# A change to a kernel

A Trainium2 kernel in Tile for eight cores. Each change is traced through the code before it is run; then its result is given, and at the end why.

## The inputs

From the reference program:

~~~python
D_MODEL = 1024
BATCH = 1
SEQ = 512
DEPTH = 1
CHUNK = 64
GMLP_BLOCK = 128
GMLP_WIDTH = D_MODEL
GMLP_GROUPS = 8
GMLP_GROUP_DIM = GMLP_WIDTH // GMLP_GROUPS
MLSTM_HEADS = 4
MLSTM_HEAD_DIM = 256
MLSTM_WIDTH = MLSTM_HEADS * MLSTM_HEAD_DIM
CONV_K = 4
FFN_DIM = 4 * D_MODEL
EPS = 1e-6
OFF_U = 0
OFF_V = OFF_U + GMLP_WIDTH
OFF_Q = OFF_V + GMLP_WIDTH
OFF_K = OFF_Q + MLSTM_WIDTH
OFF_MV = OFF_K + MLSTM_WIDTH
OFF_O = OFF_MV + MLSTM_WIDTH
OFF_I = OFF_O + MLSTM_WIDTH
OFF_F = OFF_I + MLSTM_HEADS
OFF_GA = OFF_F + MLSTM_HEADS
OFF_GB = OFF_GA + D_MODEL
IN_COLS = OFF_GB + D_MODEL
kernel_name = "hybrid_gmlp_mlstm_adaln_block"
_first_inputs = setup_float32
_narrow_inputs = setup_float32
~~~

The reference program's inputs, by name, type and shape, before any split over the cores:

~~~text
x: bfloat16 [1, 512, 1024]
c: bfloat16 [1, 1024]
w_ada: bfloat16 [1, 1024, 6144]
b_ada: bfloat16 [1, 6144]
norm1_g: bfloat16 [1, 1024]
w_in: bfloat16 [1, 1024, 8200]
conv_w: bfloat16 [1, 4, 2048]
conv_b: bfloat16 [1, 2048]
mlstm_gate_b: bfloat16 [1, 2, 4]
gmlp_ln_g: bfloat16 [1, 1024]
gmlp_ln_b: bfloat16 [1, 1024]
gmlp_ws: bfloat16 [1, 8, 128, 128]
gmlp_bs: bfloat16 [1, 8, 128]
mlstm_hn_g: bfloat16 [1, 1024]
w_out: bfloat16 [1, 1024, 1024]
norm2_g: bfloat16 [1, 1024]
w_ff1: bfloat16 [1, 1024, 4096]
w_ff2: bfloat16 [1, 4096, 1024]
final_g: bfloat16 [1024]
~~~

## The kernel

This version passes the check below.

~~~python
import math
import numpy as np
import concourse.bass as bass
from concourse import mybir
from concourse.libnrt import (
    TRN2_NUM_CORES_PER_NODE,
    PhysicalAddress,
    get_dma_mask_from_physical,
    logical_to_physical_core_id,
)
AF = mybir.ActivationFunctionType
OP = mybir.AluOpType
AX = mybir.AxisListType
BF = mybir.dt.bfloat16
F32 = mybir.dt.float32
G8 = [list(range(8))]
EPS = 1e-6
NODE = TRN2_NUM_CORES_PER_NODE
def input_shard_spec():
    ax = ("core_a", "core_b", "hbm")
    return {
        "x": (None, ax, None),
        "c": (None, ax),
        "w_ada": (None, ax, None),
        "gmlp_ln_g": (None, ax),
        "gmlp_ln_b": (None, ax),
        "mlstm_hn_g": (None, ax),
        "norm2_g": (None, ax),
        "final_g": (ax,),
        "gmlp_ws": (None, ax, None, None),
        "gmlp_bs": (None, ax, None),
        "w_out": (None, None, ax),
        "w_ff1": (None, None, ax),
        "w_ff2": (None, None, ax),
    }
def kernel(tc, ins, outs):
    nc = tc.nc
    ET = mybir.EngineType
    with (
        tc.sbuf_pool(name="sb", bufs=1) as sb,
        tc.psum_pool(name="ps", bufs=6) as psp,
        tc.psum_pool(name="psl", bufs=1) as psl,
        tc.manual_schedule(engines={ET.PE, ET.Activation, ET.DVE, ET.Pool, ET.SP}),
    ):
        emit(tc, nc, sb, psp, psl, ins, outs[0])
def emit(tc, nc, sb, psp, psl, ins, out):
    V_, S_, P_, G_ = nc.vector, nc.scalar, nc.tensor, nc.gpsimd
    def tile(shape, dt, name):
        return sb.tile(shape, dt, name=name)
    def psf():
        return psp.tile([128, 512], F32, name="pf", tag="ps")
    def psb():
        return psp.tile([128, 1024], BF, name="pb", tag="ps")
    post, lanes, link = [], [], {}
    def spread(*pairs):
        sem = lanes.pop(0)
        inc = 0
        for d, s in pairs:
            inc += post[0].remote_dma_broadcast_einops(d, s, remote_sem=sem, repeat="R p f -> S p R f")
        return sem, inc, [d for d, _ in pairs]
    def scatter(dst, src):
        sem = lanes.pop(0)
        inc = post[0].remote_dma_broadcast_einops(dst, src, remote_sem=sem, rearrange="R p S f -> S p R f")
        return sem, inc, [dst]
    def pair_send(dst, src):
        sem = lanes.pop(0)
        for arm in tc.SwitchCoreId([mybir.EngineType.Pool], n=4 * NODE):
            r = arm.logical % 8
            peer = arm.logical - r + (r ^ 1)
            phys = logical_to_physical_core_id(peer % NODE, arm.node_id_4, trn_type="TRN2")
            pa = PhysicalAddress.from_phys(phys)
            mask = get_dma_mask_from_physical(arm.pa.phys, phys)
            post[0].remote_dma(dst, src, remote_sem=sem, pid=pa.pnc, routing_id=pa.rid, dma_engine_mask=mask)
            n = bin(mask).count("1")
        return sem, n, [dst]
    def arrive(*key):
        sem, inc, outs_ = link.pop(key)
        post[0].wait_inc(sem, inc, acquire=outs_)
    def after(inst, prev):
        tc.add_manual_dep(inst.ins, prev.ins.name, mybir.DependencyInfo(mybir.DependencyClass.Sync, mybir.DependencyReason.DATA), reason="pace loads")
    tab = np.zeros((8, 20), np.float32)
    for r in range(8):
        tab[r, r] = 1.0
        tab[r, 8 + r // 2] = 1.0
        tab[r, 12 + (r // 2) * 2] = 0.5
        tab[r, 12 + (r // 2) * 2 + 1] = 0.5
    dtab = nc.inline_tensor(tab, name="seltab")
    crow = tile([1, 128], BF, "crow")
    pk1 = tile([48, 128], BF, "pk1")
    pkn = tile([8, 128], BF, "pkn")
    pk3 = tile([4, 128], BF, "pk3")
    gb8 = tile([128, 8], BF, "gb8")
    wsn = tile([128, 128], BF, "wsn")
    brow = tile([1, 128], BF, "brow")
    bsrow = tile([1, 128], BF, "bsrow")
    xt = tile([64, 1024], BF, "xt")
    dma, adma, gdma = nc.sync.dma_start, nc.scalar.dma_start, nc.gpsimd.dma_start
    nhalf = tile([128, 4], F32, "nhalf")
    V_.memset(nhalf[:], -0.5)
    dummy = tile([128, 4], F32, "dummy")
    def preload(func):
        S_.activation(dummy[:], nhalf[:], func, scale=-1.0)
    mod1 = tile([128, 8, 16], F32, "mod1")
    xg = [tile([128, 8, 256], BF, f"xg{h}") for h in range(2)]
    xoT = tile([128, 8, 64], BF, "xoT")
    other = [tile([128, 2, 256], BF, f"other{c}") for c in range(2)]
    sta = [tile([128, 8, 8], F32, f"sta{c}") for c in range(2)]
    mod2 = tile([128, 8, 32], F32, "mod2")
    mgall = [tile([128, 8, 256], BF, f"ma{c}") for c in range(2)]
    hall = [tile([128, 8, 256], BF, f"hall{c}") for c in range(2)]
    hsall = [tile([128, 8, 2], F32, f"hsall{c}") for c in range(2)]
    gfa = [[tile([128, 8, 256], BF, f"gfa{c}{f}") for f in range(4)] for c in range(2)]
    oa = {b: tile([128, 8, 128], BF, f"oa{b}") for b in (2, 3)}
    osa = {b: tile([128, 8, 1], F32, f"osa{b}") for b in (2, 3)}
    oa01 = tile([128, 8, 256], BF, "oa01")
    osa01 = tile([128, 8, 2], F32, "osa01")
    landing = [mod1, xoT, mod2, oa01, osa01] + xg + other + sta + mgall + hall + hsall + gfa[0] + gfa[1] + [d[b] for d in (oa, osa) for b in (2, 3)]
    whole = tc.collective(replica_groups=G8, shared_outs=[x[:] for x in landing], sems=23)
    cc = whole.__enter__()
    lanes.extend(cc.sems)
    post.append(cc)
    xos = tile([128, 8, 64], BF, "xos")
    preload(AF.Tanh)
    dma(out=xt[:], in_=ins["x"][0])
    wada1 = tile([128, 2048], BF, "wada1")
    dma(out=wada1[:], in_=ins["w_ada"][0][:, 0:2048])
    pid = nc.sync.partition_id()
    adma(out=crow[:], in_=ins["c"][:, :])
    adma(out=pk1[:], in_=ins["b_ada"][0].rearrange("(k p) -> k p", p=128))
    win_v = ins["w_in"][0].rearrange("(k p) n -> p k n", p=128)
    sel = tile([128, 20], F32, "sel")
    pkc = tile([10, 128], BF, "pkc")
    wg8 = tile([128, 8, 8], BF, "wg8")
    wcol = {}
    def colw(nm, off):
        w = tile([128, 8, 128], BF, f"w_{nm}")
        wcol[nm] = w
        return w[:], win_v[:, :, bass.ds(pid * 128 + off, 128)]
    wqo, wqi = colw("q", 2048)
    dma(out=wqo, in_=wqi)
    wko, wki = colw("k", 3072)
    adma(out=wg8[:], in_=win_v[:, :, 6144:6152])
    dma(out=sel[:], in_=dtab[bass.ds(pid, 1), :].to_broadcast([128, 20]))
    dma(out=pkc[0:8, :], in_=ins["conv_w"][0].rearrange("j (a n) -> j a n", a=2)[:, :, bass.ds(pid * 128, 128)])
    dma(out=pkc[8:10, :], in_=ins["conv_b"][0].rearrange("(a n) -> a n", a=2)[:, bass.ds(pid * 128, 128)])
    dma(out=wko[:, 0:4, :], in_=wki[:, 0:4, :])
    identf = tile([128, 128], F32, "identf")
    G_.memset(identf[:], 1.0)
    G_.affine_select(out=identf[:], in_=identf[:], compare_op=OP.is_equal, fill=0.0, base=0, pattern=[[-1, 128]], channel_multiplier=1)
    gdma(out=pkn[:], in_=ins["norm1_g"][0].rearrange("(k p) -> k p", p=128))
    gdma(out=gb8[:], in_=ins["mlstm_gate_b"][:, :, :].rearrange("a b c -> a (b c)").to_broadcast([128, 8]))
    triu = tile([128, 128], F32, "triu")
    G_.memset(triu[:], 1.0)
    G_.affine_select(out=triu[:], in_=triu[:], compare_op=OP.is_ge, fill=0.0, base=0, pattern=[[1, 128]], channel_multiplier=-1)
    maskb = tile([128, 128], F32, "maskb")
    G_.memset(maskb[:], 0.0)
    G_.affine_select(out=maskb[:], in_=maskb[:], compare_op=OP.is_ge, fill=1e30, base=0, pattern=[[1, 128]], channel_multiplier=-1)
    zerob = tile([128, 512], BF, "zerob")
    V_.memset(zerob[:], 0.0)
    ident = tile([128, 128], BF, "ident")
    V_.tensor_copy(ident[:], identf[:])
    zeros = tile([128, 512], F32, "zeros")
    V_.memset(zeros[:], 0.0)
    onesf = tile([128, 128], F32, "onesf")
    V_.memset(onesf[:], 1.0)
    onesb = tile([128, 1], BF, "onesb")
    V_.memset(onesb[:], 1.0)
    epsc = tile([128, 1], F32, "epsc")
    V_.memset(epsc[:], EPS)
    halfc = tile([128, 1], F32, "halfc")
    V_.memset(halfc[:], 0.5)
    onesr = tile([1, 128], BF, "onesr")
    V_.memset(onesr[:], 1.0)
    ln64 = tile([128, 1], F32, "ln64")
    V_.memset(ln64[:], math.log(64.0))
    halo = tile([128, 2, 515], BF, "halo")
    V_.memset(halo[:, :, 0:3], 0.0)
    epsD = [tile([128, 4], F32, f"epsD{c}") for c in range(2)]
    for c in range(2):
        V_.memset(epsD[c][:], EPS)
    spx = tile([128, 4], F32, "spx")
    V_.memset(spx[:, 0:1], 0.0)
    selw = tile([128, 8, 8], F32, "selw")
    V_.memset(selw[:, 0:4, :], 0.125)
    pw = psl.tile([128, 512], F32, name="pw")
    pnum = psl.tile([128, 512], F32, name="pnum")
    used = [192]
    def misc(n):
        a = used[0]
        used[0] += n
        return pw[:, a:a + n]
    def warm(n, w=192):
        for _ in range(n):
            P_.matmul(pnum[:, 0:w], zerob[:, 0:128], zerob[:, 0:w], start=True, stop=True)
    pp = misc(67)
    P_.matmul(pp[:, 0:1], crow[:, :], ident[0:1, 0:1], start=True, stop=True)
    cf = tile([128, 1], F32, "cf")
    ct = tile([128, 1], F32, "ct")
    cact = tile([128, 1], BF, "cact")
    ssq = tile([64, 2], F32, "ssq")
    rst = tile([64, 1], F32, "rst")
    junk = tile([64, 512], BF, "junk")
    junk2 = tile([64, 512], BF, "junk2")
    xs = tile([64, 1024], BF, "xs")
    xst = [tile([128, 256], BF, f"xst{h}") for h in range(2)]
    pxT = psb()
    v1 = tile([128, 56], F32, "v1")
    vC = tile([128, 10], F32, "vC")
    cbh = tile([128, 2], F32, "cbh")
    m1s = tile([128, 16], F32, "m1s")
    m1 = tile([128, 16], F32, "m1")
    A1 = tile([128, 8], F32, "A1")
    xn = [tile([128, 512], BF, f"xn{k}") for k in range(8)]
    order = [0, 1, 3, 2, 4, 5, 7, 6]
    def xn_h(h):
        for k in order[4 * h:4 * h + 4]:
            src = xg[h][:, :, (k % 4) * 64:(k % 4) * 64 + 64]
            dst = xn[k][:].rearrange("p (r t) -> p r t", t=64)
            if k in (3, 7):
                S_.activation(dst, src, AF.Identity, bias=m1[:, k:k + 1], scale=A1[:, k:k + 1])
            else:
                V_.tensor_scalar(dst, src, A1[:, k:k + 1], m1[:, k:k + 1], op0=OP.mult, op1=OP.add)
    def proj(nm, p_, js=range(8)):
        s = slice(0, 512)
        for j in js:
            k = order[j]
            P_.matmul(p_[:, s], wcol[nm][:, k, :], xn[k][:, s], start=(j == 0), stop=(j == 7))
    sqh = tile([128, 4], F32, "sqh")
    def halves(b, i):
        dsq(junk2[:, 0:512], xt[b][:, 0:512], sqh[:, i:i + 1])
        S_.activation(junk[:, 0:512], xt[b][:, 512:1024], AF.Square, accum_out=sqh[:, i + 1:i + 2])
    def halves_add(b, i):
        V_.tensor_tensor(ssq[:, b:b + 1], sqh[:, i:i + 1], sqh[:, i + 1:i + 2], op=OP.add)
    V_.scalar_tensor_tensor(junk2[:], in0=xt[:, 0:512], scalar=1.0, in1=xt[:, 0:512], op0=OP.mult, op1=OP.mult, accum_out=ssq[:, 0:1])
    S_.activation(ct[:], pp[:, 0:1], AF.Tanh, scale=0.5)
    S_.activation(junk[:], xt[:, 512:1024], AF.Square, accum_out=ssq[:, 1:2])
    V_.tensor_scalar(cf[:], pp[:, 0:1], 0.5, None, op0=OP.mult)
    V_.tensor_scalar(rst[:], ssq[:, 0:1], ssq[:, 1:2], 1024 * EPS, op0=OP.add, op1=OP.add)
    G_.tensor_tensor(rst[:], rst[:], nhalf[0:64, 0:1], op=OP.pow)
    V_.scalar_tensor_tensor(cact[:], in0=ct[:], scalar=1.0, in1=cf[:], op0=OP.add, op1=OP.mult)
    V_.tensor_scalar(xs[:], xt[:], rst[:, 0:1], 32.0, op0=OP.mult, op1=OP.mult)
    preload(AF.Softplus)
    pm = misc(16)
    warm(9)
    for j in range(16):
        P_.matmul(pm[:, j:j + 1], wada1[:, j * 128:(j + 1) * 128], cact[:, 0:1], start=True, stop=True)
    P_.matmul(pp[:, 1:49], pk1[:, :], ident[0:48, 0:48], start=True, stop=True)
    V_.tensor_copy(v1[:, 0:48], pp[:, 1:49])
    for k in range(8):
        P_.transpose(pxT[:, k * 64:(k + 1) * 64], xs[:, k * 128:(k + 1) * 128], ident[0:64, 0:64])
    i_m1s = V_.scalar_tensor_tensor(m1s[:], in0=v1[:, 0:16], scalar=0.125, in1=pm, op0=OP.mult, op1=OP.add)
    link["m", 1] = spread((mod1[:], m1s[:]))
    for h in range(2):
        i_xst = V_.tensor_copy(xst[h][:], pxT[:, h * 256:(h + 1) * 256])
        link["x", h] = spread((xg[h][:], xst[h][:]))
    after(dma(out=wko[:, 4:8, :], in_=wki[:, 4:8, :]), i_xst)
    P_.matmul(pp[:, 49:57], pkn[:, :], ident[0:8, 0:8], start=True, stop=True)
    V_.tensor_copy(v1[:, 48:56], pp[:, 49:57])
    warm(4)
    P_.matmul(pp[:, 57:67], pkc[:, :], ident[0:10, 0:10], start=True, stop=True)
    V_.tensor_copy(vC[:], pp[:, 57:67])
    V_.tensor_scalar(cbh[:], vC[:, 8:10], 0.5, None, op0=OP.mult)
    pxo = psb()
    for k in range(8):
        P_.transpose(pxo[:, k * 64:(k + 1) * 64], xt[:, k * 128:(k + 1) * 128], ident[0:64, 0:64])
    S_.copy(xos[:].rearrange("p s t -> p (s t)"), pxo[:, 0:512])
    link["x", 2] = scatter(xoT[:], xos[:])
    warm(12)
    arrive("m", 1)
    arrive("x", 0)
    arrive("x", 1)
    arrive("x", 2)
    pq = psf()
    pk_ = psf()
    dg = tile([128, 8, 128], BF, "dg")
    V_.tensor_reduce(m1[:], mod1[:].rearrange("p r j -> p j r"), axis=AX.X, op=OP.add)
    V_.scalar_tensor_tensor(A1[:], in0=m1[:, 8:16], scalar=1.0, in1=v1[:, 48:56], op0=OP.add, op1=OP.mult)
    for a in range(2):
        for j in range(4):
            (V_, G_)[a].tensor_scalar(dg[:, a * 4 + j, :], ident[:], vC[:, j * 2 + a:j * 2 + a + 1], None, op0=OP.mult)
    wn = tile([128, 8, 256], BF, "wn")
    dma(out=wsn[:], in_=ins["gmlp_ws"][0, 0])
    dma(out=wn[:, :, 128:256], in_=win_v[:, :, bass.ds(pid * 128 + 4096, 128)])
    dma(out=wn[:, :, 0:128], in_=win_v[:, :, bass.ds(pid * 128 + 1024, 128)])
    gdma(out=brow[:], in_=ins["gmlp_ln_b"][:, :])
    gdma(out=bsrow[:], in_=ins["gmlp_bs"][0])
    for nm, off in (("ga", 6152), ("u", 0)):
        o_, i_ = colw(nm, off)
        dma(out=o_, in_=i_)
    adma(out=pk3[0:1, :], in_=ins["gmlp_ln_g"][:, :])
    adma(out=pk3[1:2, :], in_=ins["mlstm_hn_g"][:, :])
    adma(out=pk3[2:3, :], in_=ins["norm2_g"][:, :])
    adma(out=pk3[3:4, :], in_=ins["final_g"][:].unsqueeze(0))
    wada2 = tile([128, 4096], BF, "wada2")
    wgb, wo = colw("gb", 7176), colw("o", 5120)
    a2 = [(wada2[:, 2048 * q:2048 * q + 2048], ins["w_ada"][0][:, 2048 + 2048 * q:4096 + 2048 * q]) for q in range(2)]
    dma(out=a2[0][0], in_=a2[0][1])
    xn_h(0)
    wgt = tile([128, 16, 4], F32, "wgt")
    wg2 = tile([128, 16], BF, "wg2")
    V_.tensor_tensor(wgt[:], wg8[:].rearrange("p k (g h) -> p (k g) h", h=4), sel[:, 8:12].unsqueeze(1).to_broadcast([128, 16, 4]), op=OP.mult)
    with nc.allow_low_precision("one-hot selection, exact in bf16"):
        V_.tensor_reduce(wg2[:], wgt[:], axis=AX.X, op=OP.add)
    gbt = tile([128, 2, 4], F32, "gbt")
    gb2 = tile([128, 2], F32, "gb2")
    V_.tensor_tensor(gbt[:], gb8[:].rearrange("p (g h) -> p g h", h=4), sel[:, 8:12].unsqueeze(1).to_broadcast([128, 2, 4]), op=OP.mult)
    V_.tensor_reduce(gb2[:], gbt[:], axis=AX.X, op=OP.add)
    xn_h(1)
    V_.tensor_copy(selw[:, 4:8, :], sel[:, 12:20].unsqueeze(1).to_broadcast([128, 4, 8]))
    mine = [tile([128, 2, 256], BF, f"mine{c}") for c in range(2)]
    def conv(c):
        p_ = psf()
        t0 = c * 256
        for i in range(2):
            for j in range(4):
                P_.matmul(p_[:, i * 256:(i + 1) * 256], dg[:, i * 4 + j, :], halo[:, i, t0 + j:t0 + j + 256], start=(j == 0), stop=(j == 3))
        return p_
    ths = [[tile([128, 256], F32, f"th{c}{i}") for i in range(2)] for c in range(2)]
    def silu_act(c, p_):
        for i in range(2):
            S_.activation(ths[c][i][:], p_[:, i * 256:(i + 1) * 256], AF.Tanh, scale=0.5, bias=cbh[:, i:i + 1])
    def silu_dve(c, p_):
        for i in range(2):
            V_.tensor_scalar(ths[c][i][:], ths[c][i][:], 1.0, None, op0=OP.add)
        for i in range(2):
            last = V_.scalar_tensor_tensor(mine[c][:, i, :], in0=p_[:, i * 256:(i + 1) * 256], scalar=vC[:, 8 + i:9 + i], in1=ths[c][i][:], op0=OP.add, op1=OP.mult)
        link["e", c] = pair_send(other[c][:], mine[c][:])
        arrive("e", c)
        return last
    def load_after(inst, *pairs):
        for i, (o, src) in enumerate(pairs):
            d = dma(out=o, in_=src)
            if i == 0:
                after(d, inst)
    wout = tile([128, 8, 128], BF, "wout")
    wff1 = tile([128, 8, 512], BF, "wff1")
    wff1p = wff1[:].rearrange("p k (q f) -> p k f q", f=4)
    wc = tile([128, 8, 4, 128], BF, "wc")
    def wc_part(a, n):
        return wc[:, a:a + n, :, :].rearrange("q r f n -> q r (f n)"), ins["w_ff2"][0, a * 512:(a + n) * 512, :].rearrange("(r q f) n -> q r (f n)", q=128, f=4)
    pnat = [None, None]
    def nat(c, b):
        if b == 0:
            pnat[c] = psf()
        t0 = (2 * c + b) * 128
        for k in range(8):
            P_.matmul(pnat[c][:, b * 256:(b + 1) * 256], xn[k][:, t0:t0 + 128], wn[:, k, :], start=(k == 0), stop=(k == 7))
    Mb = tile([128, 512], BF, "Mb")
    dM = tile([128, 4, 128], F32, "dM")
    E = [tile([128, 512 - 128 * b], BF, f"E{b}") for b in range(4)]
    def dmask(c):
        V_.tensor_tensor(dM[:, 2 * c:2 * c + 2, :], Mb[:, c * 256:(c + 1) * 256].rearrange("p (b t) -> p b t", t=128), maskb[:].unsqueeze(1).to_broadcast([128, 2, 128]), op=OP.add)
    def expo(b, t0, t1, masked=False):
        src = dM[:, b, :] if masked else Mb[:, t0:t1]
        S_.activation(E[b][:, t0 - b * 128:t1 - b * 128], src, AF.Exp, scale=-1.0, bias=ac[:, b:b + 1])
    V = tile([128, 4, 129], BF, "V")
    V_.memset(V[:, :, 128:129], 1.0)
    def vcopy(c):
        S_.copy(V[:, 2 * c:2 * c + 2, 0:128], pnat[c][:].rearrange("p (b n) -> p b n", n=256)[:, :, 128:256])
    Mc = tile([128, 4], F32, "Mc")
    pmc = misc(4)
    def mcol(b):
        P_.matmul(pmc[:, b:b + 1], Mb[:, b * 128:(b + 1) * 128], ident[:, 0:1], start=True, stop=True)
    sm = tile([128, 4], F32, "sm")
    P = [tile([128, 512 - 128 * b], BF, f"P{b}") for b in range(4)]
    pend = {}
    def scores(c):
        t1 = (c + 1) * 256
        todo = []
        for b in range(2 * c + 2):
            t0 = max(b * 128, c * 256)
            todo.append((b, t0, t1 - t0))
        banks = []
        outs_ = []
        off = 512
        for b, t0, n in todo:
            if off + n > 512:
                banks.append(psf())
                off = 0
            s = banks[-1][:, off:off + n]
            off += n
            tt = t0 - c * 256
            P_.matmul(s, mine[b // 2][:, 1, (b % 2) * 128:(b % 2 + 1) * 128], mine[c][:, 0, tt:tt + n], start=True, stop=False)
            P_.matmul(s, other[b // 2][:, 1, (b % 2) * 128:(b % 2 + 1) * 128], other[c][:, 0, tt:tt + n], start=False, stop=True)
            outs_.append((b, t0, n, s))
        pend[c] = outs_
    def pmul_one(c, i):
        b, t0, n, s = pend[c][i]
        e0 = t0 - b * 128
        return V_.tensor_tensor(P[b][:, e0:e0 + n], s, E[b][:, e0:e0 + n], op=OP.mult)
    def pmul(c):
        for i in range(len(pend[c])):
            last = pmul_one(c, i)
        return last
    pn = [pnum[:, tb * 129:(tb + 1) * 129] for tb in range(3)] + [misc(129)]
    den = tile([128, 4], F32, "den")
    gvn = tile([128, 4, 128], BF, "gvn")
    st = [tile([128, 4, 2], F32, f"st{c}") for c in range(2)]
    bn = tile([128, 8, 6], F32, "bn")
    sq = tile([128, 2, 4], F32, "sqm")
    Dt = tile([128, 4], F32, "Dt")
    def nums(c):
        for b in range(2):
            tb = 2 * c + b
            for s in range(tb + 1):
                P_.matmul(pn[tb], P[s][:, (tb - s) * 128:(tb - s + 1) * 128], V[:, s, :], start=(s == 0), stop=(s == tb))
    def gelu_nat(c):
        S_.activation(gvn[:, 2 * c:2 * c + 2, :], pnat[c][:].rearrange("p (b n) -> p b n", n=256)[:, :, 0:128], AF.Gelu_apprx_tanh)
    def bnstat(c, src, kind, extra=None):
        for b in range(2):
            j = c * 4 + kind * 2 + b
            V_.bn_stats(bn[:, j, :], src(2 * c + b))
            if extra is not None:
                next(extra)
        for b in range(2):
            j = c * 4 + kind * 2 + b
            V_.bn_aggr(st[c][:, kind * 2 + b, :], bn[:, j, :])
            if extra is not None:
                next(extra, None)
    def stat_send(c, *more):
        V_.tensor_tensor(sq[:, c, :], st[c][:, :, 0], st[c][:, :, 0], op=OP.mult)
        done = V_.tensor_tensor(st[c][:, :, 1], st[c][:, :, 1], sq[:, c, :], op=OP.add)
        link["st", c] = spread((sta[c][:], st[c][:].rearrange("p b f -> p (b f)")), *more)
        return done
    def floors(c):
        d = den[:, 2 * c:2 * c + 2]
        D = Dt[:, 2 * c:2 * c + 2]
        for b in range(2):
            V_.tensor_copy(den[:, 2 * c + b:2 * c + b + 1], pn[2 * c + b][:, 128:129])
        yield
        V_.scalar_tensor_tensor(D, in0=d, scalar=-1.0, in1=sm[:, 2 * c:2 * c + 2], op0=OP.mult, op1=OP.max)
        yield
        V_.tensor_tensor(D, d, D, op=OP.max)
        yield
        V_.scalar_tensor_tensor(epsD[c][:, 2:4], in0=D, scalar=EPS, in1=D, op0=OP.mult, op1=OP.mult)
        yield
    red = [tile([128, 4, 2], F32, f"red{c}") for c in range(2)]
    rs = [tile([128, 4], F32, f"rs{c}") for c in range(2)]
    def stat_use(c):
        tm = tile([128, 8, 8], F32, f"tm{c}")
        first = V_.tensor_tensor(tm[:], sta[c][:].rearrange("p r f -> p f r"), selw[:], op=OP.mult)
        V_.tensor_reduce(red[c][:].rearrange("p b f -> p (b f)"), tm[:], axis=AX.X, op=OP.add)
        V_.tensor_tensor(rs[c][:], red[c][:, :, 0], red[c][:, :, 0], op=OP.mult)
        V_.tensor_tensor(rs[c][:], red[c][:, :, 1], rs[c][:], op=OP.subtract)
        V_.tensor_tensor(rs[c][:], rs[c][:], epsD[c][:], op=OP.add)
        G_.tensor_tensor(rs[c][:], rs[c][:], nhalf[:], op=OP.pow)
        return first
    acts = {}
    def gate(nm, c):
        t0 = c * 256
        p_ = psf()
        for k in range(8):
            P_.matmul(p_[:, 0:256], wcol[nm][:, k, :], xn[k][:, t0:t0 + 256], start=(k == 0), stop=(k == 7))
        a = tile([128, 256], BF, f"{nm}_a{c}")
        if nm == "u":
            S_.activation(a[:], p_[:, 0:256], AF.Gelu_apprx_tanh)
        else:
            S_.activation(a[:], p_[:, 0:256], AF.Tanh, scale=0.5)
        acts[nm, c] = a
    head_src = lambda tb: pn[tb][:, 0:128]
    gelu_src = lambda tb: gvn[:, tb, :]
    U1 = [None, None]
    UZ = [None, None]
    Gt = [None, None]
    def premerge_a(c):
        u1 = tile([128, 256], BF, f"U1{c}")
        S_.activation(u1[:], acts["ga", c][:], AF.Identity, bias=halfc[:, 0:1], scale=0.5)
        V_.tensor_tensor(u1[:], u1[:], acts["u", c][:], op=OP.mult)
        U1[c] = u1
    def premerge_b(c):
        gt = tile([128, 256], BF, f"Gt{c}")
        S_.activation(gt[:], acts["gb", c][:], AF.Identity, bias=v2h[:, 0:1], scale=v2h[:, 0:1])
        Gt[c] = gt
    vn = tile([128, 4, 128], BF, "vn")
    hn = tile([128, 4, 128], BF, "hn")
    mix = {}
    fin_m = {}
    def hv(c):
        for b in range(2):
            tb = 2 * c + b
            V_.tensor_scalar(vn[:, tb, :], gvn[:, tb, :], red[c][:, b, 0:1], rs[c][:, b:b + 1], op0=OP.subtract, op1=OP.mult)
        for b in range(2):
            tb = 2 * c + b
            last = V_.tensor_scalar(hn[:, tb, :], pn[tb][:, 0:128], red[c][:, 2 + b, 0:1], rs[c][:, 2 + b:3 + b], op0=OP.subtract, op1=OP.mult)
        return last
    def mixalloc(c):
        mix[c] = psb(), psf()
    def mixtr(c):
        phT, pmix = mix[c]
        for b in range(2):
            P_.matmul(pmix[:, b * 128:(b + 1) * 128], vn[:, 2 * c + b, :], wsT[:], start=True, stop=True)
        for b in range(2):
            P_.transpose(phT[:, b * 128:(b + 1) * 128], hn[:, 2 * c + b, :], ident[:])
    def combz(c):
        phT, pmix = mix[c]
        uz = tile([128, 256], BF, f"UZ{c}")
        V_.scalar_tensor_tensor(uz[:].rearrange("p (b t) -> p b t", t=128), in0=pmix[:, 0:256].rearrange("p (b t) -> p b t", t=128), scalar=v2[:, 0:1], in1=T2[:].unsqueeze(1).to_broadcast([128, 2, 128]), op0=OP.mult, op1=OP.add)
        V_.tensor_tensor(uz[:], uz[:], U1[c][:], op=OP.mult)
        UZ[c] = uz
    def comb(c):
        phT, pmix = mix[c]
        m1 = tile([128, 256], BF, f"m1{c}")
        m = tile([128, 256], BF, f"m{c}")
        V_.tensor_tensor(m1[:], phT[:, 0:256], Gt[c][:], op=OP.mult)
        V_.scalar_tensor_tensor(m1[:], in0=acts["o", c][:], scalar=1.0, in1=m1[:], op0=OP.add, op1=OP.mult)
        done = V_.tensor_tensor(m[:], m1[:], UZ[c][:], op=OP.add)
        link["ma", c] = spread((mgall[c][:], m[:]))
        return done
    hT = tile([128, 512], BF, "hT")
    hTt = tile([128, 4, 128], BF, "hTt")
    own = tile([128, 4], F32, "own")
    A2 = tile([128, 1], F32, "A2")
    sh2 = tile([128, 8], BF, "sh2")
    b1r = tile([1, 512], BF, "b1r")
    b1p = b1r[:].rearrange("p (q f) -> p f q", f=4)
    po_, hq_, hA_ = {}, {}, {}
    def out_mm(c):
        po_[c] = psf()
        for k in range(8):
            P_.matmul(po_[c][:, 0:256], wout[:, k, :], mgall[c][:, k, :], start=(k == 0), stop=(k == 7))
    def out_h(c):
        h = hT[:, c * 256:(c + 1) * 256]
        V_.scalar_tensor_tensor(h, in0=po_[c][:, 0:256], scalar=own[:, 0:1], in1=xoT[:].rearrange("p r t -> p (r t)")[:, c * 256:(c + 1) * 256], op0=OP.mult, op1=OP.add)
        hq_[c] = tile([128, 256], BF, f"hq{c}")
        hA_[c] = tile([128, 256], BF, f"hA{c}")
        S_.activation(hq_[c][:], h, AF.Square)
        return V_.tensor_scalar(hA_[c][:], h, A2[:, 0:1], None, op0=OP.mult)
    def out_st(c):
        pst = misc(2)
        for b in range(2):
            P_.matmul(pst[:, b:b + 1], hq_[c][:, b * 128:(b + 1) * 128], onesb[:], start=True, stop=True)
        s = tile([128, 2], F32, f"hs{c}")
        V_.tensor_copy(s[:], pst)
        link["h", c] = spread((hall[c][:], hA_[c][:]), (hsall[c][:], s[:]))
    def residual(c):
        pt = psb()
        for b in range(2):
            P_.transpose(pt[:, b * 128:(b + 1) * 128], hT[:, (2 * c + b) * 128:(2 * c + b + 1) * 128], ident[:])
        S_.copy(hTt[:, 2 * c:2 * c + 2, :], pt[:, 0:256].rearrange("p (b t) -> p b t", t=128))
    def rstd_cols(src, nb, name):
        r = tile([128, nb], F32, name)
        V_.tensor_reduce(r[:], src, axis=AX.X, op=OP.add)
        S_.activation(r[:], r[:], AF.Sqrt, scale=1.0 / 1024, bias=epsc[:, 0:1])
        V_.reciprocal(r[:], r[:])
        return r
    pff = {}
    std_, r2_, srow_, ft_ = {}, {}, {}, {}
    def ff1_mm(c, f):
        pff[c, f] = psf()
        p_ = pff[c, f][:, 0:256]
        for k in range(8):
            P_.matmul(p_, wff1p[:, k, f, :], hall[c][:, k, :], start=(k == 0), stop=False)
    def ff1_r(c):
        r2 = tile([128, 2], F32, f"hr{c}")
        sd = tile([128, 2], BF, f"sd{c}")
        first = V_.tensor_reduce(r2[:], hsall[c][:].rearrange("p r b -> p b r"), axis=AX.X, op=OP.add)
        S_.activation(sd[:], r2[:], AF.Sqrt, scale=1.0 / 1024, bias=epsc[:, 0:1])
        V_.tensor_scalar(r2[:], r2[:], 1.0 / 1024, EPS, op0=OP.mult, op1=OP.add)
        V_.reciprocal(r2[:], r2[:])
        std_[c], r2_[c] = sd, r2
        return first
    def ff1_row(c):
        prow = psf()
        for b in range(2):
            P_.matmul(prow[0:1, b * 128:(b + 1) * 128], std_[c][:, b:b + 1], ident[:], start=True, stop=True)
        srow_[c] = tile([1, 256], BF, f"srow{c}")
        S_.copy(srow_[c][:], prow[0:1, 0:256])
    def ff1_aug(c, f):
        P_.matmul(pff[c, f][:, 0:256], b1p[0:1, f, :], srow_[c][0:1, :], start=False, stop=True)
    def ff1_act(c, f):
        p_ = pff[c, f][:, 0:256]
        ft_[c, f] = tile([128, 256], BF, f"ft{c}{f}")
        t1 = tile([128, 256], BF, f"t1{c}{f}")
        S_.activation(t1[:], p_, AF.Relu)
        V_.tensor_tensor(ft_[c, f][:], t1[:], t1[:], op=OP.mult)
    pf2 = {}
    def ff_send(c, f):
        link["f", c, f] = spread((gfa[c][f][:], ft_[c, f][:]))
    def ff2(c, f, blocks=(0, 1)):
        for b in blocks:
            if f == 0:
                pf2[c, b] = psf()
            for r in range(8):
                P_.matmul(pf2[c, b][:, 0:128], gfa[c][f][:, r, b * 128:(b + 1) * 128], wc[:, r, f, :], start=(f == 0 and r == 0), stop=(f == 3 and r == 7))
    gf = tile([128, 2, 128], F32, "gf")
    def fin(c, bs, name):
        nb = len(bs)
        y = tile([128, nb * 128], BF, f"y{name}")
        h2 = tile([128, nb, 128], F32, f"h2{name}")
        s = tile([128, nb], F32, f"os{name}")
        hj = tile([128, 128], F32, f"hj{name}")
        for i, b in enumerate(bs):
            V_.scalar_tensor_tensor(h2[:, i, :], in0=pf2[c, b][:, 0:128], scalar=r2_[c][:, b:b + 1], in1=gf[:, 0, :], op0=OP.mult, op1=OP.mult)
        V_.tensor_tensor(h2[:], h2[:], hTt[:, 2 * c + bs[0]:2 * c + bs[0] + nb, :], op=OP.add)
        for i in range(nb):
            S_.activation(hj[:], h2[:, i, :], AF.Square, accum_out=s[:, i:i + 1])
        V_.tensor_tensor(y[:].rearrange("p (b n) -> p b n", n=128), h2[:], gf[:, 1, :].unsqueeze(1).to_broadcast([128, nb, 128]), op=OP.mult)
        return y, s
    def scale_out(b, src, r, split):
        ot = tile([128, 8, 128], BF, f"ot{b}")
        o = ot[:].rearrange("p r n -> p (r n)")
        if split == "dve":
            V_.tensor_scalar(ot[:], src, r, None, op0=OP.mult)
            dma(out=out[0, b * 128:(b + 1) * 128, :], in_=o)
        elif split == "act":
            S_.activation(ot[:], src, AF.Copy, scale=r)
            dma(out=out[0, b * 128:(b + 1) * 128, :], in_=o)
        else:
            V_.tensor_scalar(ot[:, 0:6, :], src[:, 0:6, :], r, None, op0=OP.mult)
            S_.activation(ot[:, 6:8, :], src[:, 6:8, :], AF.Copy, scale=r)
            dma(out=out[0, b * 128:(b + 1) * 128, 0:768], in_=o[:, 0:768])
            adma(out=out[0, b * 128:(b + 1) * 128, 768:1024], in_=o[:, 768:1024])
    def rstd_out(n, osa, nb):
        return rstd_cols(osa[:].rearrange("p r b -> p b r"), nb, f"or{n}")
    proj("q", pq, range(4))
    proj("k", pk_, range(4))
    proj("q", pq, range(4, 8))
    pg = misc(8)
    for b in range(4):
        for k in range(8):
            P_.matmul(pg[:, b * 2:b * 2 + 2], xn[k][:, b * 128:(b + 1) * 128], wg2[:, 2 * k:2 * k + 2], start=(k == 0), stop=(k == 7))
    gv = tile([128, 4, 2], F32, "gv")
    V_.tensor_tensor(gv[:], pg.rearrange("p (b g) -> p b g", g=2), gb2[:].unsqueeze(1).to_broadcast([128, 4, 2]), op=OP.add)
    sp = tile([128, 4], F32, "sp")
    S_.activation(sp[:], gv[:, :, 1], AF.Softplus, scale=-1.0)
    preload(AF.Exp)
    V_.tensor_tensor_scan(spx[:, 1:4], sp[:, 0:3], zeros[:, 0:3], 0.0, OP.add, OP.add)
    V_.tensor_copy(halo[:, 0, 3:515], pq[:])
    proj("k", pk_, range(4, 6))
    pF = misc(4)
    P_.matmul(pF, triu[:], sp[:], start=True, stop=False)
    P_.matmul(pF, onesf[:], spx[:], start=False, stop=True)
    proj("k", pk_, range(6, 8))
    Fn = tile([128, 4], F32, "Fn")
    ac = tile([128, 4], F32, "ac")
    acb = tile([128, 4], BF, "acb")
    V_.tensor_copy(Fn[:], pF)
    V_.tensor_tensor(acb[:], gv[:, :, 0], Fn[:], op=OP.add)
    V_.tensor_tensor(ac[:], gv[:, :, 0], Fn[:], op=OP.add)
    pab = psf()
    for b in range(4):
        P_.matmul(pab[:, b * 128:(b + 1) * 128], acb[:, b:b + 1].to_broadcast([128, 128]), ident[:], start=True, stop=True)
    pws = psb()
    P_.transpose(pws[:, 0:128], wsn[:], ident[:])
    V_.tensor_copy(halo[:, 1, 3:515], pk_[:])
    V_.tensor_tensor_scan(Mb[:, 0:256], pab[:, 0:256], zeros[:, 0:256], 0.0, OP.max, OP.max)
    dmask(0)
    wsT = tile([128, 128], BF, "wsT")
    V_.tensor_copy(wsT[:], pws[:, 0:128])
    V_.memset(wsT[64:128, 0:64], 0.0)
    pc0 = conv(0)
    silu_act(0, pc0)
    pc1 = conv(1)
    expo(0, 0, 128, True)
    expo(0, 128, 256)
    expo(1, 128, 256, True)
    silu_act(1, pc1)
    i_ex0 = silu_dve(0, pc0)
    load_after(i_ex0, a2[1])
    V_.tensor_tensor_scan(Mb[:, 256:512], pab[:, 256:512], zeros[:, 0:256], Mb[:, 255:256], OP.max, OP.max)
    nat(0, 0)
    nat(0, 1)
    vcopy(0)
    for b in range(4):
        mcol(b)
    dmask(1)
    expo(0, 256, 512)
    expo(1, 256, 512)
    expo(2, 384, 512)
    expo(2, 256, 384, True)
    expo(3, 384, 512, True)
    V_.tensor_tensor(Mc[:], pmc, Fn[:], op=OP.subtract)
    i_ex1 = silu_dve(1, pc1)
    load_after(i_ex1, wgb)
    scores(0)
    i_p0 = pmul(0)
    S_.activation(sm[:], Mc[:], AF.Exp, scale=-1.0, bias=ln64[:, 0:1])
    preload(AF.Gelu_apprx_tanh)
    v2 = tile([128, 4], F32, "v2")
    v2h = tile([128, 1], F32, "v2h")
    m2s = tile([128, 32], F32, "m2s")
    mod2r = tile([128, 4, 8], F32, "mod2r")
    nat(1, 0)
    nums(0)
    nat(1, 1)
    pp3 = psb()
    P_.transpose(pp3[:, 16:20], pk3[:, :], ident[0:4, 0:4])
    gelu_nat(0)
    bnstat(0, head_src, 1)
    V_.tensor_copy(v2[:], pp3[:, 16:20])
    V_.tensor_scalar(v2h[:], v2[:, 1:2], 0.25, None, op0=OP.mult)
    bnstat(0, gelu_src, 0)
    i_ss0 = stat_send(0)
    load_after(i_ss0, wo, (wout[:], ins["w_out"][0].rearrange("(k p) n -> p k n", p=128)), (wff1[:, 0:4, :], ins["w_ff1"][0].rearrange("(k p) n -> p k n", p=128)[:, 0:4, :]))
    rrow = tile([1, 128], BF, "rrow")
    scores(1)
    pr = psf()
    P_.matmul(pr[0:1, 0:128], onesb[:], wsT[:], start=True, stop=True)
    S_.copy(rrow[:], pr[0:1, 0:128])
    gelu_nat(1)
    S_.copy(V[:, 2:4, 0:128], pnat[1][:].rearrange("p (b n) -> p b n", n=256)[:, :, 128:256])
    fl = floors(0)
    next(fl)
    for s in range(3):
        pmul_one(1, s)
        next(fl)
    pmul_one(1, 3)
    arrive("st", 0)
    i_tm0 = stat_use(0)
    load_after(i_tm0, (wff1[:, 4:8, :], ins["w_ff1"][0].rearrange("(k p) n -> p k n", p=128)[:, 4:8, :]))
    bnstat(1, gelu_src, 0)
    gate("ga", 0)
    pm2 = misc(32)
    for j in range(32):
        P_.matmul(pm2[:, j:j + 1], wada2[:, j * 128:(j + 1) * 128], cact[:, 0:1], start=True, stop=True)
    nums(1)
    P_.matmul(pr[:, 128:256], brow[:], rrow[:], start=True, stop=False)
    P_.matmul(pr[:, 128:256], onesr[:], bsrow[:], start=False, stop=True)
    gate("u", 0)
    fl = floors(1)
    next(fl)
    bnstat(1, head_src, 1, fl)
    i_hv0 = hv(0)
    load_after(i_hv0, wc_part(0, 4))
    V_.scalar_tensor_tensor(m2s[:], in0=v1[:, 16:48], scalar=0.125, in1=pm2, op0=OP.mult, op1=OP.add)
    i_ss1 = stat_send(1, (mod2[:], m2s[:]))
    T2 = tile([128, 128], F32, "T2")
    S_.copy(T2[:], pr[:, 128:256])
    gate("gb", 0)
    premerge_a(0)
    premerge_b(0)
    gate("o", 0)
    mixalloc(0)
    mixtr(0)
    combz(0)
    i_m0 = comb(0)
    load_after(i_m0, wc_part(4, 4))
    gate("ga", 1)
    gate("u", 1)
    gate("gb", 1)
    arrive("st", 1)
    stat_use(1)
    V_.tensor_reduce(mod2r[:].rearrange("p a b -> p (a b)"), mod2[:].rearrange("p r j -> p j r"), axis=AX.X, op=OP.add)
    mf = mod2r[:]
    tmo = tile([128, 4, 8], F32, "tmo")
    V_.tensor_tensor(tmo[:], mf, sel[:, 0:8].unsqueeze(1).to_broadcast([128, 4, 8]), op=OP.mult)
    V_.tensor_reduce(own[:], tmo[:], axis=AX.X, op=OP.add)
    V_.scalar_tensor_tensor(A2[:], in0=own[:, 2:3], scalar=1.0, in1=v2[:, 2:3], op0=OP.add, op1=OP.mult)
    V_.tensor_copy(sh2[:], mf[:, 1, :])
    premerge_a(1)
    hv(1)
    premerge_b(1)
    gate("o", 1)
    arrive("ma", 0)
    out_mm(0)
    i_hA0 = out_h(0)
    mixalloc(1)
    mixtr(1)
    pb1 = psf()
    def pb1_mm(ks):
        for k in ks:
            P_.matmul(pb1[0:1, :], sh2[:, k:k + 1], wff1[:, k, :], start=(k == 0), stop=(k == 7))
    pb1_mm(range(4))
    out_st(0)
    pb1_mm(range(4, 8))
    combz(1)
    arrive("h", 0)
    comb(1)
    preload(AF.Sqrt)
    S_.copy(b1r[:], pb1[0:1, :])
    pgf = psf()
    P_.matmul(pgf[:, 0:128], own[:, 3:4].to_broadcast([128, 128]), identf[:], start=True, stop=True)
    P_.matmul(pgf[:, 128:256], v2[:, 3:4].to_broadcast([128, 128]), identf[:], start=True, stop=True)
    S_.copy(gf[:].rearrange("p a n -> p (a n)"), pgf[:, 0:256])
    residual(0)
    i_r0 = ff1_r(0)
    ff1_mm(0, 0)
    ff1_row(0)
    ff1_mm(0, 1)
    ff1_aug(0, 0)
    ff1_aug(0, 1)
    ff1_act(0, 0)
    arrive("ma", 1)
    ff_send(0, 0)
    out_mm(1)
    out_h(1)
    ff1_act(0, 1)
    ff1_mm(0, 2)
    ff1_aug(0, 2)
    out_st(1)
    ff_send(0, 1)
    ff1_act(0, 2)
    ff_send(0, 2)
    ff1_mm(0, 3)
    ff1_aug(0, 3)
    ff1_act(0, 3)
    arrive("f", 0, 0)
    ff_send(0, 3)
    residual(1)
    ff2(0, 0)
    arrive("h", 1)
    ff1_r(1)
    ff1_mm(1, 0)
    ff1_row(1)
    ff1_mm(1, 1)
    ff1_aug(1, 0)
    ff1_aug(1, 1)
    ff1_mm(1, 2)
    ff1_aug(1, 2)
    ff1_mm(1, 3)
    ff1_aug(1, 3)
    for f in range(4):
        ff1_act(1, f)
        if f == 1:
            arrive("f", 0, 1)
        if f == 3:
            arrive("f", 0, 2)
            arrive("f", 0, 3)
        ff_send(1, f)
    for f in range(1, 4):
        ff2(0, f)
    y01, s01 = fin(0, [0, 1], "a")
    arrive("f", 1, 0)
    ff2(1, 0)
    arrive("f", 1, 1)
    ff2(1, 1)
    link["o", 0] = spread((oa01[:], y01[:]), (osa01[:], s01[:]))
    arrive("f", 1, 2)
    ff2(1, 2)
    arrive("f", 1, 3)
    ff2(1, 3)
    y2, s2 = fin(1, [0], "b")
    link["o", 2] = spread((oa[2][:], y2[:]), (osa[2][:], s2[:]))
    y3, s3 = fin(1, [1], "c")
    arrive("o", 0)
    link["o", 3] = spread((oa[3][:], y3[:]), (osa[3][:], s3[:]))
    r01 = rstd_out(0, osa01, 2)
    scale_out(0, oa01[:, :, 0:128], r01[:, 0:1], "dve")
    scale_out(1, oa01[:, :, 128:256], r01[:, 1:2], "act")
    arrive("o", 2)
    arrive("o", 3)
    whole.__exit__(None, None, None)
    r2o = rstd_out(2, osa[2], 1)
    scale_out(2, oa[2][:], r2o[:, 0:1], "dve")
    r3o = rstd_out(3, osa[3], 1)
    scale_out(3, oa[3][:], r3o[:, 0:1], "both")
~~~

## The check

Each version is built for the chip and then run in the instruction-level simulator with its race detector on. The run must end, and the outputs must be finite and agree with the reference within bounds. A version can fail by a data race, a semaphore race, a deadlock, NaN or inf, wrong values, a read of memory that it has not written, or a refusal by the build. The simulator fills memory that was never written with NaN and refuses most reads of bytes that still belong to an earlier tile. Tile gives a tile its slot at its first write; tiles of one tag take their slots in the order in which the code first writes them, while other ready work may be reordered; a deadlock over slots is found when the kernel is built. The race detector takes semaphore waits and drains, with what follows from them, as order. Queue order serves between TensorE's matmuls and transposes, except in the row-tile case below; on another engine it does not order a compute instruction's write after an earlier compute instruction's read, whatever the distance. It also counts as data races, when nothing orders them, two engines on one PSUM bank and 32-partition quadrant, reads included; two matmuls from different row tiles of one tiling mode into one bank and quadrant; and two Pool instructions in which different Q7 cores both read or both write the same 16 partitions, the cores being counted from each operand's start partition. A wait on an engine's compute instruction covers its earlier compute instructions. Most reads of SBUF or PSUM bytes last written under another tensor's name are refused, padding included.

## Change 1, to the kernel above

~~~diff
--- before.py
+++ after.py
@@ -256,20 +256,14 @@
     after(dma(out=wko[:, 4:8, :], in_=wki[:, 4:8, :]), i_xst)
     P_.matmul(pp[:, 49:57], pkn[:, :], ident[0:8, 0:8], start=True, stop=True)
     V_.tensor_copy(v1[:, 48:56], pp[:, 49:57])
-    warm(4)
+    warm(7)
     P_.matmul(pp[:, 57:67], pkc[:, :], ident[0:10, 0:10], start=True, stop=True)
     V_.tensor_copy(vC[:], pp[:, 57:67])
     V_.tensor_scalar(cbh[:], vC[:, 8:10], 0.5, None, op0=OP.mult)
-    pxo = psb()
-    for k in range(8):
-        P_.transpose(pxo[:, k * 64:(k + 1) * 64], xt[:, k * 128:(k + 1) * 128], ident[0:64, 0:64])
-    S_.copy(xos[:].rearrange("p s t -> p (s t)"), pxo[:, 0:512])
-    link["x", 2] = scatter(xoT[:], xos[:])
     warm(12)
     arrive("m", 1)
     arrive("x", 0)
     arrive("x", 1)
-    arrive("x", 2)
     pq = psf()
     pk_ = psf()
     dg = tile([128, 8, 128], BF, "dg")
@@ -582,20 +576,21 @@
                 pf2[c, b] = psf()
             for r in range(8):
                 P_.matmul(pf2[c, b][:, 0:128], gfa[c][f][:, r, b * 128:(b + 1) * 128], wc[:, r, f, :], start=(f == 0 and r == 0), stop=(f == 3 and r == 7))
-    gf = tile([128, 2, 128], F32, "gf")
-    def fin(c, bs, name):
-        nb = len(bs)
-        y = tile([128, nb * 128], BF, f"y{name}")
-        h2 = tile([128, nb, 128], F32, f"h2{name}")
-        s = tile([128, nb], F32, f"os{name}")
-        hj = tile([128, 128], F32, f"hj{name}")
-        for i, b in enumerate(bs):
-            V_.scalar_tensor_tensor(h2[:, i, :], in0=pf2[c, b][:, 0:128], scalar=r2_[c][:, b:b + 1], in1=gf[:, 0, :], op0=OP.mult, op1=OP.mult)
-        V_.tensor_tensor(h2[:], h2[:], hTt[:, 2 * c + bs[0]:2 * c + bs[0] + nb, :], op=OP.add)
-        for i in range(nb):
-            S_.activation(hj[:], h2[:, i, :], AF.Square, accum_out=s[:, i:i + 1])
-        V_.tensor_tensor(y[:].rearrange("p (b n) -> p b n", n=128), h2[:], gf[:, 1, :].unsqueeze(1).to_broadcast([128, nb, 128]), op=OP.mult)
-        return y, s
+    gf = tile([128, 2, 128], BF, "gf")
+    gcol = tile([128, 2], BF, "gcol")
+    def wc_gain(a):
+        w = wc[:, a:a + 4, :, :].rearrange("p r f n -> p (r f) n")
+        V_.tensor_tensor(w, w, gf[:, 0, :].unsqueeze(1).to_broadcast([128, 16, 128]), op=OP.mult)
+    def fin_h(c, b, h2):
+        V_.scalar_tensor_tensor(h2, in0=pf2[c, b][:, 0:128], scalar=r2_[c][:, b:b + 1], in1=hTt[:, 2 * c + b, :], op0=OP.mult, op1=OP.add)
+    def fin_s(h2, s):
+        S_.activation(hj[:], h2, AF.Square, accum_out=s)
+    def fin_y(y, h2, nb):
+        V_.tensor_tensor(y, h2, gf[:, 1, :].unsqueeze(1).to_broadcast([128, nb, 128]), op=OP.mult)
+    hj = tile([128, 128], F32, "hj")
+    h2f = tile([128, 4, 128], F32, "h2f")
+    yb = tile([128, 4, 128], BF, "yb")
+    os_ = tile([128, 4], F32, "os")
     def scale_out(b, src, r, split):
         ot = tile([128, 8, 128], BF, f"ot{b}")
         o = ot[:].rearrange("p r n -> p (r n)")
@@ -610,8 +605,14 @@
             S_.activation(ot[:, 6:8, :], src[:, 6:8, :], AF.Copy, scale=r)
             dma(out=out[0, b * 128:(b + 1) * 128, 0:768], in_=o[:, 0:768])
             adma(out=out[0, b * 128:(b + 1) * 128, 768:1024], in_=o[:, 768:1024])
-    def rstd_out(n, osa, nb):
-        return rstd_cols(osa[:].rearrange("p r b -> p b r"), nb, f"or{n}")
+    def rstd_a(src, nb, n):
+        r = tile([128, nb], F32, f"or{n}")
+        V_.tensor_reduce(r[:], src[:].rearrange("p r b -> p b r"), axis=AX.X, op=OP.add)
+        return r
+    def rstd_b(r):
+        S_.activation(r[:], r[:], AF.Sqrt, scale=1.0 / 1024, bias=epsc[:, 0:1])
+    def rstd_c(r):
+        V_.reciprocal(r[:], r[:])
     proj("q", pq, range(4))
     proj("k", pk_, range(4))
     proj("q", pq, range(4, 8))
@@ -630,6 +631,12 @@
     pF = misc(4)
     P_.matmul(pF, triu[:], sp[:], start=True, stop=False)
     P_.matmul(pF, onesf[:], spx[:], start=False, stop=True)
+    pxo = psb()
+    for k in range(8):
+        P_.transpose(pxo[:, k * 64:(k + 1) * 64], xt[:, k * 128:(k + 1) * 128], ident[0:64, 0:64])
+    S_.copy(xos[:].rearrange("p s t -> p (s t)"), pxo[:, 0:512])
+    link["x", 2] = scatter(xoT[:], xos[:])
+    arrive("x", 2)
     proj("k", pk_, range(6, 8))
     Fn = tile([128, 4], F32, "Fn")
     ac = tile([128, 4], F32, "ac")
@@ -721,7 +728,6 @@
     next(fl)
     bnstat(1, head_src, 1, fl)
     i_hv0 = hv(0)
-    load_after(i_hv0, wc_part(0, 4))
     V_.scalar_tensor_tensor(m2s[:], in0=v1[:, 16:48], scalar=0.125, in1=pm2, op0=OP.mult, op1=OP.add)
     i_ss1 = stat_send(1, (mod2[:], m2s[:]))
     T2 = tile([128, 128], F32, "T2")
@@ -734,7 +740,7 @@
     mixtr(0)
     combz(0)
     i_m0 = comb(0)
-    load_after(i_m0, wc_part(4, 4))
+    load_after(i_m0, wc_part(0, 4))
     gate("ga", 1)
     gate("u", 1)
     gate("gb", 1)
@@ -745,6 +751,8 @@
     tmo = tile([128, 4, 8], F32, "tmo")
     V_.tensor_tensor(tmo[:], mf, sel[:, 0:8].unsqueeze(1).to_broadcast([128, 4, 8]), op=OP.mult)
     V_.tensor_reduce(own[:], tmo[:], axis=AX.X, op=OP.add)
+    V_.tensor_copy(gcol[:, 0:1], own[:, 3:4])
+    V_.tensor_copy(gcol[:, 1:2], v2[:, 3:4])
     V_.scalar_tensor_tensor(A2[:], in0=own[:, 2:3], scalar=1.0, in1=v2[:, 2:3], op0=OP.add, op1=OP.mult)
     V_.tensor_copy(sh2[:], mf[:, 1, :])
     premerge_a(1)
@@ -754,6 +762,7 @@
     arrive("ma", 0)
     out_mm(0)
     i_hA0 = out_h(0)
+    load_after(i_hA0, wc_part(4, 4))
     mixalloc(1)
     mixtr(1)
     pb1 = psf()
@@ -769,11 +778,13 @@
     preload(AF.Sqrt)
     S_.copy(b1r[:], pb1[0:1, :])
     pgf = psf()
-    P_.matmul(pgf[:, 0:128], own[:, 3:4].to_broadcast([128, 128]), identf[:], start=True, stop=True)
-    P_.matmul(pgf[:, 128:256], v2[:, 3:4].to_broadcast([128, 128]), identf[:], start=True, stop=True)
+    P_.matmul(pgf[:, 0:128], gcol[:, 0:1].to_broadcast([128, 128]), ident[:], start=True, stop=True)
+    P_.matmul(pgf[:, 128:256], gcol[:, 1:2].to_broadcast([128, 128]), ident[:], start=True, stop=True)
     S_.copy(gf[:].rearrange("p a n -> p (a n)"), pgf[:, 0:256])
     residual(0)
     i_r0 = ff1_r(0)
+    wc_gain(0)
+    wc_gain(4)
     ff1_mm(0, 0)
     ff1_row(0)
     ff1_mm(0, 1)
@@ -819,28 +830,38 @@
         ff_send(1, f)
     for f in range(1, 4):
         ff2(0, f)
-    y01, s01 = fin(0, [0, 1], "a")
+    for b in range(2):
+        fin_h(0, b, h2f[:, b, :])
+        fin_s(h2f[:, b, :], os_[:, b:b + 1])
+    fin_y(yb[:, 0:2, :], h2f[:, 0:2, :], 2)
     arrive("f", 1, 0)
     ff2(1, 0)
     arrive("f", 1, 1)
     ff2(1, 1)
-    link["o", 0] = spread((oa01[:], y01[:]), (osa01[:], s01[:]))
+    link["o", 0] = spread((oa01[:], yb[:, 0:2, :].rearrange("p b n -> p (b n)")), (osa01[:], os_[:, 0:2]))
     arrive("f", 1, 2)
     ff2(1, 2)
     arrive("f", 1, 3)
     ff2(1, 3)
-    y2, s2 = fin(1, [0], "b")
-    link["o", 2] = spread((oa[2][:], y2[:]), (osa[2][:], s2[:]))
-    y3, s3 = fin(1, [1], "c")
     arrive("o", 0)
-    link["o", 3] = spread((oa[3][:], y3[:]), (osa[3][:], s3[:]))
-    r01 = rstd_out(0, osa01, 2)
-    scale_out(0, oa01[:, :, 0:128], r01[:, 0:1], "dve")
-    scale_out(1, oa01[:, :, 128:256], r01[:, 1:2], "act")
+    for b in (2, 3):
+        link["o", b] = spread((oa[b][:], yb[:, b, :]), (osa[b][:], os_[:, b:b + 1]))
     arrive("o", 2)
     arrive("o", 3)
     whole.__exit__(None, None, None)
-    r2o = rstd_out(2, osa[2], 1)
-    scale_out(2, oa[2][:], r2o[:, 0:1], "dve")
-    r3o = rstd_out(3, osa[3], 1)
-    scale_out(3, oa[3][:], r3o[:, 0:1], "both")
+    r01 = rstd_a(osa01, 2, 0)
+    fin_h(1, 0, h2f[:, 2, :])
+    rstd_b(r01)
+    fin_s(h2f[:, 2, :], os_[:, 2:3])
+    fin_y(yb[:, 2:3, :], h2f[:, 2:3, :], 1)
+    fin_h(1, 1, h2f[:, 3, :])
+    fin_s(h2f[:, 3, :], os_[:, 3:4])
+    fin_y(yb[:, 3:4, :], h2f[:, 3:4, :], 1)
+    rstd_c(r01)
+    scale_out(0, oa01[:, :, 0:128], r01[:, 0:1], "dve")
+    scale_out(1, oa01[:, :, 128:256], r01[:, 1:2], "dve")
+    for b in (2, 3):
+        r = rstd_a(osa[b], 1, b)
+        rstd_b(r)
+        rstd_c(r)
+        scale_out(b, oa[b][:], r[:, 0:1], "dve" if b == 2 else "both")
~~~

### Trace

1. The hunks, in order.
- Load phase: `warm(4)` becomes `warm(7)` (bank `pnum`). The `pxo` transposes, the copy into `xos`, the `scatter` and `arrive("x", 2)` leave this place.
- Definitions: `gf` becomes bf16, and `gcol` [128,2] bf16 is new. `wc_gain`, `fin_h`, `fin_s` and `fin_y` replace `fin`. `hj`, `h2f`, `yb` and `os_` become shared tiles. `rstd_out` is split into `rstd_a`, `rstd_b` and `rstd_c`.
- Gate phase: the `pxo` block (tag "ps") comes back after `pF`, before `proj("k", pk_, range(6, 8))`.
- `wc_part(0, 4)` now loads after `i_m0`, and `wc_part(4, 4)` after `i_hA0`.
- `gcol` is filled from `own` and `v2`, and the `pgf` matmuls use `gcol` with `ident`.
- `wc_gain(0)` and `wc_gain(4)` follow `ff1_r(0)`.
- Tail: blocks 0 and 1 use the new helpers, the sends of blocks 2 and 3 move, and the `fin_*` calls of blocks 2 and 3 follow `whole.__exit__`.

2. `warm(7)`: do three more matmuls disturb `pnum`? Each has `start=True, stop=True` on columns 0..191 with zeros from `zerob`. They come long before `nums(0)`, whose first matmul per column range restarts. These are TensorE writes in queue order, so nothing changes in value.

3. Does the moved `pxo` upset the slots of tag "ps"? There are six slots. The write order is now pxT, pq, pk_, pxo, pab, pws, then pc0. The first six fit without reuse. The seventh, pc0, takes the slot of pxT, whose last readers are the `xst` copies. pc1 needs one more: pq is read last by `V_.tensor_copy(halo[:, 0, 3:515], pq[:])`, which conv itself needs anyway, and pxo is read last by the `S_.copy` into `xos`. Neither waits on anything later than pc1, so no slot cycle forms.

4. Do the transposes break the open group in `pk_`? The group has run j = 0..5 and continues at j = 6 and 7. The PSUM page of the Trainium skill says that a clear of the written-bits covers the bank holding the output and the quadrants written. `pxo` is a different tile, hence a different bank from `pk_`, and `pF` in `pw` is already finished with its `start=False, stop=True`. The accumulation survives.

5. Is `xoT` still delivered before its reader? `S_.copy(xos...)` needs only `xt` and `ident`. The scatter follows on Pool, then `arrive("x", 2)` acquires `xoT`. The first reader is `out_h(0)`, far below. Lanes are popped in the same code order on every core: 1 + 2 + 1 + 2 + 2 + 2 + 2 + 8 + 3 = 23, which equals `sems=23`. The semaphore count agrees.

6. `gcol`: who writes it? `V_.tensor_copy(gcol[:, 0:1], own[:, 3:4])` follows the reduce that makes `own`, and `v2` was copied from `pp3` earlier. Both columns are written before the `pgf` matmuls. Operands are now bf16 on both sides, output fp32 in PSUM, and ScalarE copies 256 columns into the bf16 `gf`. Legal, with one rounding of the gains.

7. `wc_gain(0)` views `wc[:, 0:4]` as [128, 16, 128] and multiplies by `gf[:, 0, :]` broadcast over 16; `wc_gain(4)` does the remaining half. `(r f)` is contiguous, and both inputs start at partition 0. It reads bytes of both loads, and the second load waits for `i_hA0`, an earlier VectorE instruction, so VectorE does not wait on itself. `gf` comes from a ScalarE copy already issued, whose producers precede it. `ff2(0, 0)` is the first TensorE reader and comes later. The algebra holds: the gain is per output column n, so scaling `wc[..., n]` scales `pf2[..., n]`, and `fin_h` then needs only `r2_` and `hTt`.

8. `fin_h` has one PSUM input (`pf2`) and one SBUF tensor (`hTt`), output `h2f` fp32. `fin_s` writes `os_` through `accum_out`. Shared `hj` is written only by ScalarE. For blocks 0 and 1 the loop runs b = 0 and 1: `h2f[:, 0:2]`, `os_[:, 0:2]`, then `fin_y(yb[:, 0:2, :], ...)`. The send of `yb[:, 0:2, :]` flattened to [128, 256] matches `oa01` [128, 8, 256] and comes after those writes. Block pair 0 and 1 is sound.

9. Blocks 2 and 3: who writes `yb[:, 2, :]` and `os_[:, 2:3]` before they are sent? Code order in the tail:
- `arrive("o", 0)`
- `for b in (2, 3): link["o", b] = spread((oa[b][:], yb[:, b, :]), (osa[b][:], os_[:, b:b + 1]))`
- `arrive("o", 2)`, `arrive("o", 3)`, `whole.__exit__`
- `r01 = rstd_a(osa01, 2, 0)`
- `fin_h(1, 0, h2f[:, 2, :])`, `fin_s(... os_[:, 2:3])`, `fin_y(yb[:, 2:3, :], ...)`, then the same for index 3.

Trip b = 2 reads `yb[:, 2, :]` (bytes 512..767 of each row of 1024) and `os_` column 2. Trip b = 3 reads bytes 768..1023 and column 3. The only earlier writes to `yb` cover bytes 0..511, and those to `os_` cover columns 0 and 1. Neither tile has a memset. No older write reached them under these names.

10. Could dependency tracking put the writes first? The language tracks read-after-write against accesses already traced. A write traced after the read becomes write-after-read, so `fin_y(yb[:, 2:3, :])` is held behind the send, not ahead of it. `spread` posts the transfer at its call and returns a count; nothing printed defers the read. `arrive` and `whole.__exit__` also stand between, so the data for these blocks has to have arrived before the writers are reached. The early read occurs on every schedule.

11. Consequence: every core ships unwritten bytes into `oa[2]`, `osa[2]`, `oa[3]` and `osa[3]`. The simulator fills such memory with NaN, so if the read itself were let through, `rstd_a(osa[2], 1, 2)` and `scale_out` would carry NaN to rows 256..511. The later values in `yb[:, 2:4]` are never sent.

12. Remaining place: `r01` through `rstd_a`, `rstd_b` and `rstd_c` runs VectorE, ScalarE, VectorE on one tile, and tracked dependencies order them. `scale_out(1, ..., "dve")` is legal. Output rows 0..255 look right.

13. Weighing: steps 2 to 8 and 12 close. Step 9 is certain on all cores. It is met when the Pool queue sends block 2, before any output of blocks 2 and 3 exists. The first fault is a read of never-written SBUF by the remote DMA; NaN in the outputs is the same fault seen later and is the second-ranked label. The forecast is a failure by an unwritten read.

Verdict before the run: it reads memory that it has not written, or goes out of bounds (chance of passing: 2 in 100).

### Result

The version read memory that it had not written, or went out of bounds.

~~~text
concourse.bass_interp.WorkerFailure: Worker process crashed during simulation: 1 (exit code 1), 2 (exit code 1), 3 (exit code 1), 4 (exit code 1), 5 (exit code 1), 6 (exit code 1), 7 (exit code 1), 8 (exit code 1)
Worker 1 raised RuntimeError: Attempt to read data for sbuf tensor yb_411 (id: 150) accessed memory that's uninitialized
(The other workers' errors are in this exception's `raised`, and on stderr.)
~~~

## Trying a fix

Step 9 found this fault: the message's `yb_411` is the tile `yb`, whose blocks 2 and 3 the `for b in (2, 3)` loop sends before `fin_y` writes them. `os_` columns 2 and 3 share the slip. The writers must precede the sends, inside the collective.

~~~diff
--- before.py
+++ after.py
@@ -845,9 +845,4 @@
     ff2(1, 3)
     arrive("o", 0)
-    for b in (2, 3):
-        link["o", b] = spread((oa[b][:], yb[:, b, :]), (osa[b][:], os_[:, b:b + 1]))
-    arrive("o", 2)
-    arrive("o", 3)
-    whole.__exit__(None, None, None)
     r01 = rstd_a(osa01, 2, 0)
     fin_h(1, 0, h2f[:, 2, :])
@@ -858,4 +853,9 @@
     fin_s(h2f[:, 3, :], os_[:, 3:4])
     fin_y(yb[:, 3:4, :], h2f[:, 3:4, :], 1)
+    for b in (2, 3):
+        link["o", b] = spread((oa[b][:], yb[:, b, :]), (osa[b][:], os_[:, b:b + 1]))
+    arrive("o", 2)
+    arrive("o", 3)
+    whole.__exit__(None, None, None)
     rstd_c(r01)
     scale_out(0, oa01[:, :, 0:128], r01[:, 0:1], "dve")
~~~

Each send now reads `yb` and `os_` after their traced writers, so its read waits for them. `arrive("o", 0)` still precedes the read of `osa01`, and that read waits only for sends which depend on nothing later, so no cycle between cores forms. The lane order and the count of 23 stay. The remaining risks are a fault hidden so far in the in-place scaling of `wc` or the moved scatter, and the bf16 rounding of the gains; all look sound. Chance of passing: 87 in 100.

The patched version passed the check.

The pass confirms that blocks 2 and 3 are now written before they are sent, and that the hunks of change 1 pass together; none was tested alone, and the patched version was not run on a chip. The patch cures the fault. It gives up only the placement of `rstd_a`, `rstd_b` and the `fin_*` calls of these blocks below `whole.__exit__`. The printed code shows no other place to mend.

## Why change 1 failed

The deciding rule is in the code's order, and the message bears it out: a dependency ties a read to writes issued before it, so a write issued later waits behind the read and cannot feed it. Before the change, `fin` returned `y2, s2` and `y3, s3`, and each send took those results as its sources, so it could not be written above its writers. The shared tiles `yb` and `os_` removed that protection.

A chip would be harmed (not run): each core would push whatever SBUF held, and rows 256 to 511 of the output would be computed from it.

The trace in hindsight. The forecast was right, by the real cause; step 9 decided it, listing the writers below the sends. One clause in step 10 is false: "so the data for these blocks has to have arrived before the writers are reached". `arrive` calls `wait_inc`, which executes nothing by default and holds no engine; later accesses of the acquired `oa` and `osa` wait, and the late writers touch neither. Besides waiting for their own inputs, the late writes of `yb` and `os_` wait behind the send's read of those slices, so the finding stands. Recounted and right: 23 lanes, six slots before `pc0`, bytes 512..767 and 768..1023. The result confirms that the read is refused before the NaN path of step 11, which therefore was not run.

To carry over. When a change splits a helper and moves its calls among sends, list for each sent slice the instruction that writes it, and check that it is issued before the send; a write issued later only waits behind the read.
